# A change to a kernel

A Trainium2 kernel in raw Bass. Each change is traced through the code before it is run; then its result is given, and at the end why.

## The inputs

From the reference program:

~~~python
D_MODEL = 1024
BATCH = 1
SEQ = 256
DEPTH = 2
N_A_LAYERS = DEPTH // 2
N_B_LAYERS = DEPTH - N_A_LAYERS
HEAD_DIM = 64
N_HEADS_A = D_MODEL // HEAD_DIM
WIDTH_A = N_HEADS_A * HEAD_DIM
DECAY_LORA = 64
ICLR_LORA = 64
N_HEADS_B = D_MODEL // HEAD_DIM
WIDTH_B = N_HEADS_B * HEAD_DIM
MOBA_BLOCK = 256
MOBA_TOPK = 3
QUERY_CHUNK = 16
ROPE_THETA = 500000.0
ROPE_DIM = HEAD_DIM // 4
RMS_EPS = 1e-6
GN_EPS = 64e-5
NEG = -1e30
DEPTH_2 = 1
N_META = 16
EPS = 1e-6
BLOCK = 128
D_RNN = D_MODEL
RG_BLOCKS = 8
RG_BS = D_RNN // RG_BLOCKS
CONV_W = 4
RG_C = 8.0
MLA_HEADS = 16
Q_LORA = 384
KV_LORA = 256
QK_NOPE = 64
QK_ROPE = 32
V_DIM = 64
ROPE_BASE = 10000.0
PEER_HEADS = 8
PEER_NKEYS = 128
PEER_EXPERTS = PEER_NKEYS * PEER_NKEYS
PEER_QDIM = 256
PEER_TOPK = 16
IN_SIZES = (D_RNN, D_RNN, Q_LORA, KV_LORA, QK_ROPE, D_MODEL, D_MODEL)
IN_SPLITS = tuple(int(s) for s in np.cumsum(IN_SIZES)[:-1])
D_IN = int(sum(IN_SIZES))
_drawn_inputs = setup_inputs
def setup_inputs(seed=0):
    out = dict(first_inputs(seed))
    for name, value in second_inputs(seed + 1).items():
        if name != "x":
            out[name + "_2"] = value
    return out
def setup_inputs(seed=0):
    import zlib
    import numpy as np
    out = dict(_drawn_inputs(seed))
    spreads = {}
    factors = {'gn_w_a': 3.192,
     'gn_b_a': 3.029,
     'norm_kv': 5.745,
     'k_norm': 6.43,
     'norm_b': 5.958,
     'q_norm_b': 8.0,
     'norm1_g_2': 15.472,
     'rg_ba_2': 64.0,
     'rg_bx_2': 64.0,
     'q_norm_g_2': 34.015,
     'kv_norm_g_2': 41.901,
     'norm2_g_2': 121.979,
     'final_g_2': 183.979,
     'conv_b_2': 8.0}
    for name, (base, spread) in spreads.items():
        noise = np.random.default_rng([zlib.crc32(name.encode()), seed]).standard_normal(out[name].shape)
        drawn = base * np.exp(spread * noise) if base else spread * noise
        out[name] = jnp.asarray(drawn.astype(out[name].dtype))
    for name, factor in factors.items():
        out[name] = (out[name] * factor).astype(out[name].dtype)
    return out
~~~

## The kernel

This version passes the check below. Parts that the changes do not touch are left out, as marked.

~~~python
from contextlib import ExitStack
import numpy as np
import concourse.bass as bass
from concourse import mybir
F32 = mybir.dt.float32
U32 = mybir.dt.uint32
ALU = mybir.AluOpType
ACT = mybir.ActivationFunctionType
AX = mybir.AxisListType
P = 128
D = 1024
KT = D // P
T = 256
NM = 16
S = NM + T
TT = T // P
# ... lines 17 to 31 left out
def weight_slots():
    out = [("lora", 2 * KT * LORA)]
    for name in ("k", "v", "r", "g"):
        out += [((name, half, kp), SLOT) for half in range(2) for kp in range(KT // 2)]
    out += [(("out_a", m), SLOT) for m in range(KT)]
    out += [(("kb", m), SLOT) for m in range(KT)] + [(("qb", m), SLOT) for m in range(KT)]
    out += [(("vb", half, kp), SLOT) for half in range(2) for kp in range(KT // 2)]
    out += [(("gateb", m), SLOT) for m in range(KT)]
# ... lines 40 to 55 left out
CONST_WIDTHS = [
    ("ident", P), ("ones", P), ("iota", TOPK), ("headones", P), ("rotate", P), ("cum_in", P), ("cum_ex", P), ("carry", 2),
# ... lines 58 to 76 left out
def constants():
# ... lines 78 to 90 left out
    put("rotate", rot)
# ... lines 92 to 123 left out
def pack_weights(w):
# ... lines 125 to 135 left out
    def rows(m, half, kp):
        return tiles(m[kp * 2 * P:(kp + 1) * 2 * P, half * 512:(half + 1) * 512])
# ... lines 138 to 143 left out
    wide = {
        "k": a[:, ak:ak + D], "v": a[:, av:av + D], "r": a[:, :D], "g": a[:, ag:ag + D], "vb": kv[:, D:],
    }
    panels = {
        "out_a": w["w_out_a"][0], "kb": kv[:, :D], "qb": wb[:, :D], "gateb": wb[:, D:], "out_b": w["w_out_b"][0],
# ... lines 149 to 154 left out
    for key, width in weight_slots():
        if key == "lora":
            m = np.concatenate([tiles(a[:, D:D + LORA]), tiles(a[:, aad:aad + LORA])], 1)
        elif key[0] == "kr":
            m = tiles(np.tile(kr[:, swap] if key[1] else kr, (1, 4)))
        elif key[0] == "vm":
            m = tiles(ukv_v[:, key[1] * 512:(key[1] + 1) * 512])
        elif key[0] == "qr":
            m = np.concatenate([panel(uq_a, key[1]), panel(uq_b, key[1])], 1)
        elif key[0] in wide:
# ... lines 165 to 171 left out
        self.handle, self.count = handle, 0
# ... lines 173 to 178 left out
class Core:
    def __init__(self, nc, ctx):
# ... lines 181 to 185 left out
        self.banks = [ctx.enter_context(nc.psum_tensor(f"bank{i}", [P, 512], F32)) for i in range(8)]
        self.bank_full = [Signal(self.sem(f"bank{i}_full")) for i in range(8)]
        self.bank_free = [Signal(self.sem(f"bank{i}_free")) for i in range(8)]
        self.slot_loaded = [self.sem(f"slot{i}_loaded") for i in range(RING)]
        self.weights_used = Signal(self.sem("weights_used"))
        self.chain = {e: Signal(self.sem(f"{e}_chain")) for e in ("act", "dve", "pool")}
        self.bank_at = {}
# ... lines 193 to 197 left out
    def sem(self, name):
        return self.ctx.enter_context(self.nc.semaphore(name))
    def counted(self, name):
        return Signal(self.sem(name))
    def sbuf(self, name, width):
        return self.ctx.enter_context(self.nc.sbuf_tensor(name, [P, width], F32))
    def claim(self, pe, key, b=None):
        if b is None:
            b = self.next_bank
            self.next_bank = (b + 1) % 8
        n = self.bank_full[b].count
        if n:
            pe.wait_ge(self.bank_free[b].handle, n)
        self.bank_at[key] = (b, n + 1)
        self.bank_full[b].count += 1
        return self.banks[b]
    def full(self, key):
        return self.bank_full[self.bank_at[key][0]].handle, 1
    def filled(self, eng, key):
        b, n = self.bank_at[key]
        eng.wait_ge(self.bank_full[b].handle, n)
        return self.banks[b]
    def free(self, key):
        return self.bank_free[self.bank_at[key][0]].handle, 1
    def copied(self, eng, key):
        b, n = self.bank_at[key]
        eng.wait_ge(self.bank_free[b].handle, n)
    def weights(self, pe, key):
        n = self.slot_no[key]
        pe.wait_ge(self.slot_loaded[n % RING], 16 * (n // RING + 1))
        return self.ring[n % RING]
    def used_by(self, key, bank_key):
        b, n = self.bank_at[bank_key]
        self.slot_freed[self.slot_no[key]] = (self.bank_full[b].handle, n)
    def used_now(self, key):
        handle, one = self.weights_used.up()
        self.slot_freed[self.slot_no[key]] = (handle, self.weights_used.count)
        return handle, one
# ... lines 236 to 253 left out
def cst_of(g):
    def part(name, a=0, b=None):
        at, w = CONST_AT[name]
        return g.cst[:, at + a:at + (w if b is None else b)]
    return part
# ... lines 259 to 263 left out
def time_mix(nc, core, g):
    claim, full, filled, free, copied, link = core.claim, core.full, core.filled, core.free, core.copied, core.link
# ... lines 266 to 298 left out
    gate_sigmoid, key_squares, norms, scaled = sig("gate_sigmoid"), sig("key_squares"), sig("norms"), sig("scaled")
# ... lines 300 to 302 left out
    with nc.Block() as block:
        @block.tensor
        def _(pe):
# ... lines 306 to 311 left out
            slot = core.weights(pe, "lora")
            for n, name in enumerate(("w", "a")):
                bank = claim(pe, ("lora", name))
                for k in range(KT):
                    pe.wait_ge(mixed.handle, n * KT + k + 1)
                    w = slot[:, (n * KT + k) * LORA:(n * KT + k + 1) * LORA]
                    mm = nc.tensor.matmul(bank[0:LORA, 0:T], w, mix[name][:, k, :], start=k == 0, stop=k == KT - 1)
                mm.then_inc(*full(("lora", name)))
            core.used_by("lora", ("lora", "a"))
# ... lines 321 to 331 left out
            def project(n, name):
                pe.wait_ge(mixed.handle, 2 * KT + n + 1)
                for half in range(2):
                    banks = [claim(pe, (name, t, half)) for t in range(TT)]
                    for kp in range(KT // 2):
                        key = (name, half, kp)
                        slot = core.weights(pe, key)
                        for t in range(TT):
                            for i in range(2):
                                k = 2 * kp + i
                                mm = nc.tensor.matmul(banks[t][:, :], mix[name][:, k, t * P:(t + 1) * P],
                                                      slot[:, i * 512:(i + 1) * 512], start=k == 0, stop=k == KT - 1)
                            if kp == KT // 2 - 1:
                                mm.then_inc(*full((name, t, half)))
                        if kp < KT // 2 - 1:
                            mm.then_inc(*core.used_now(key))
                        else:
                            core.used_by(key, (name, TT - 1, half))
            for n, name in enumerate(("k", "v", "r")):
                project(n, name)
# ... lines 352 to 365 left out
            project(3, "g")
            for t in range(TT):
                for n, (name, src) in enumerate(zip(turn_names, (KK, R, K, A))):
                    pe.wait_ge(scaled.handle, 4 * t + n + 1)
                    for quad in range(2):
                        key = ("turn", name, t, quad)
                        bank = claim(pe, key)
                        for i in range(4):
                            j = 4 * quad + i
                            mm = nc.tensor.transpose(bank[:, i * P:(i + 1) * P], tok(src, t)[:, j * P:(j + 1) * P], cst("ident"))
                        mm.then_inc(*full(key))
            for quad in range(2):
                copied(pe, ("turn", "b", TT - 1, quad))
# ... lines 379 to 471 left out
            for t in range(TT):
                pe.wait_ge(y_ready.handle, t + 1)
                for quad in range(2):
                    key = ("turn", "y", t, quad)
                    bank = claim(pe, key)
                    for i in range(4):
                        j = 4 * quad + i
                        mm = nc.tensor.transpose(bank[:, i * P:(i + 1) * P], tok(A, t)[:, j * P:(j + 1) * P], cst("ident"))
                    mm.then_inc(*full(key))
            for quad in range(2):
                copied(pe, ("turn", "y", TT - 1, quad))
            for m in range(KT):
                key = ("out_a", m)
                slot = core.weights(pe, key)
                bank = claim(pe, key)
                for k in range(KT):
                    mm = nc.tensor.matmul(bank[:, 0:T], slot[:, k * P:(k + 1) * P], kT[:, k, :], start=k == 0, stop=k == KT - 1)
                mm.then_inc(*full(key))
                core.used_by(key, key)
        @block.scalar
        def _(act):
# ... lines 493 to 531 left out
            for half in range(2):
                for t in range(TT):
                    bank = filled(act, ("g", t, half))
                    nc.scalar.activation(tok(G, t)[:, half * 512:(half + 1) * 512], bank[:, :], ACT.Sigmoid)\
                      .then_inc(*gate_sigmoid.up())
# ... lines 537 to 551 left out
            for quad in range(2):
                filled(act, ("turn", "b", TT - 1, quad))
# ... lines 554 to 594 left out
        def _(dve):
# ... lines 596 to 657 left out
            for half in range(2):
                for t in range(TT):
                    key = ("g", t, half)
                    dve.wait_ge(gate_sigmoid.handle, 2 * half + t + 1)
# ... lines 662 to 680 left out
            def prepare(t):
                extra, gate = tok(K, t), tok(G, t)
# ... lines 683 to 689 left out
                lk(nc.vector.tensor_tensor(extra, extra, gate, ALU.mult))
                lk(nc.vector.tensor_tensor(gate, gate, rows[0], ALU.mult))
# ... lines 692 to 716 left out
                    for grp in range(4):
                        at = slice(4 * grp, 4 * grp + 4)
                        if lev < 6:
                            key = ("dx", c, lev, grp)
                            bank = filled(dve, key)
                            nc.vector.copy_predicated(X[:, at, :], level("level", lev), tiles(bank[:, :], P)).then_inc(*free(key))
                        key = ("dt", c, lev, grp)
                        bank = filled(dve, key)
                        nc.vector.copy_predicated(XT[:, at, :], level("level_t", lev), tiles(bank[:, :], P)).then_inc(*free(key))
                    if c == 1 and lev == 2:
                        centre(0)
                    if c == 1 and lev == 4:
                        vary(0)
                    if (c, lev) in ((0, 3), (1, 1)):
                        prepare(1 - c)
                if c == 0:
                    bank = filled(dve, "state")
                    copied(dve, "carry")
                    nc.vector.tensor_tensor(tiles(state, HD), tiles(bank[:, :], HD), head_bcast(carry, KT), ALU.mult)\
                      .then_inc(*state_ready.up())
                    dve.wait_ge(state_ready.handle, 1)
                    dve.sem_inc(*free("state"))
                if c == 1:
                    finish_y(0)
            centre(1)
            vary(1)
            finish_y(1)
            for t in range(TT):
                key = ("turn", "y", t, 0)
                bank = filled(dve, key)
                nc.vector.tensor_copy(turned["y"][:, 0:4, t * P:(t + 1) * P], tiles(bank[:, :], P)).then_inc(*free(key))
            for m in range(KT):
                key = ("out_a", m)
                bank = filled(dve, key)
                nc.vector.tensor_tensor(x[:, m, :], x[:, m, :], bank[:, 0:T], ALU.add).then_inc(*free(key))
        @block.gpsimd
        def _(pool):
            nc.gpsimd.memset(g.eps[:, 0:1], RMS_EPS)
            nc.gpsimd.memset(g.eps[:, 1:2], GN_EPS).then_inc(*g.eps_set.up())
            pool.wait_ge(g.eps_set.handle, 1)
            filled(pool, "ss_a")
            nc.gpsimd.memset(unit[13][LORA:LORA + 1, 0:2 * T], 1.0).then_inc(*ones_set.up())
            pool.wait_ge(ones_set.handle, 1)
            pool.wait_ge(scaled.handle, 1)
            for n in range(2):
                pool.dma_start(rows[n], g.row(3 + n)).then_inc(*g.rows_reloaded.dma())
        @block.sync
        def _(sp):
            for n in range(2):
                at = slice(n * KT * S // 2, (n + 1) * KT * S // 2)
                sp.dma_start(g.res[:, at], g.res_in[:, at]).then_inc(*g.x_loaded[n].dma())
            first = 2 * P
            sp.dma_start(g.cst[:, 0:first], g.cst_in[:, 0:first]).then_inc(*g.ones_loaded.dma())
            sp.dma_start(g.vec, g.vec_in).then_inc(*g.vec_loaded.dma())
            core.load_weights(sp, g.stream, 1)
            sp.dma_start(lora2[0:LORA + 1, :], g.low2_in).then_inc(*g.lora_loaded.dma())
            core.load_weights(sp, g.stream, RING)
            sp.dma_start(g.cst[:, first:], g.cst_in[:, first:]).then_inc(*g.cst_loaded.dma())
            for n in range(3):
                sp.dma_start(rows[n], g.row(n)).then_inc(*g.rows_loaded.dma())
            core.load_weights(sp, g.stream, core.slot_no[("out_a", KT - 1)] + 1 + RING)
def moba(nc, core, g):
    claim, full, filled, free, copied, link = core.claim, core.full, core.filled, core.free, core.copied, core.link
    cst, vec = cst_of(g), vec_of(g)
    unit = [core.arena[:, 2048 * i:2048 * (i + 1)] for i in range(16)]
    x = tiles(g.res, S)[:, :, NM:]
    rstd = g.wide[:, 0:T]
    squares, xn = tiles(unit[15], T), {"kb": tiles(unit[0], T), "qb": tiles(unit[1], T)}
    rotated = {"kb": unit[2], "qb": unit[3]}
    V, gate = unit[4], unit[5]
    raw, sq = {"kb": unit[6], "qb": unit[7]}, {"kb": unit[8], "qb": unit[9]}
    scratch = unit[10]
    PT, SC = core.arena[:, 6 * 2048:9 * 2048], core.arena[:, 12 * 2048:15 * 2048]
    O, OT = unit[10], tiles(unit[11], T)
    row_max, den = g.small[:, 0:2 * H], g.small[:, 2 * H:4 * H]
    W3 = 3 * P
    def sig(name):
        return core.counted("b_" + name)
    normed, k_scaled, q_scaled = sig("normed"), sig("k_scaled"), sig("q_scaled")
    head_squares = {"kb": sig("k_squares"), "qb": sig("q_squares")}
# ... lines 797 to 802 stand in the diff
        @block.tensor
        def _(pe):
            pe.wait_ge(g.squared_b.handle, KT)
            bank = claim(pe, "ss_b")
            for j in range(KT):
                mm = nc.tensor.matmul(bank[:, 0:T], cst("ones"), squares[:, j, :], start=j == 0, stop=j == KT - 1)
            mm.then_inc(*full("ss_b"))
            def project(name, src, p):
                key = (name, "pair", p)
                bank = claim(pe, key)
# ... lines 813 to 819 stand in the diff
                    if m % 2 == 0:
                        mm.then_inc(*core.used_now((name, m)))
                mm.then_inc(*full(key))
                core.used_by((name, 2 * p + 1), key)
            def head_sums(name, p):
                pe.wait_ge(head_squares[name].handle, p + 1)
                key = (name, "sum", p)
                bank = claim(pe, key)
                nc.tensor.matmul(bank[:, :], cst("headones"), pair(sq[name], p), start=True, stop=True).then_inc(*full(key))
            def rotate(name, p):
                pe.wait_ge(scaled[name].handle, p + 1)
                key = (name, "rot", p)
                bank = claim(pe, key)
# ... lines 833 to 841 stand in the diff
                    key = ("vb", half, kp)
                    slot = core.weights(pe, key)
                    for t in range(TT):
                        for i in range(2):
                            k = 2 * kp + i
                            mm = nc.tensor.matmul(banks[t][:, :], xn["kb"][:, k, t * P:(t + 1) * P],
                                                  slot[:, i * 512:(i + 1) * 512], start=k == 0, stop=k == KT - 1)
                        if kp == KT // 2 - 1:
                            mm.then_inc(*full(("vb", t, half)))
                    if kp < KT // 2 - 1:
# ... lines 852 to 869 stand in the diff
            def turn(h):
                pe.wait_ge(probs.handle, h + 1)
                key = ("pt_b", h)
                bank = claim(pe, key, 3 + h % 2)
                for i in range(3):
                    mm = nc.tensor.transpose(bank[:, i * P:(i + 1) * P], SC[:, h * W3 + i * P:h * W3 + (i + 1) * P], cst("ident"))
                mm.then_inc(*full(key))
            def weigh(h):
                copied(pe, ("pt_b", h))
                key = ("o_b", h // 4)
                if h % 4 == 0:
                    claim(pe, key, 6 + h // 4 % 2)
                bank = core.banks[core.bank_at[key][0]]
                pt = PT[:, h * W3:(h + 1) * W3]
                out = [bank[:, (4 * t + h % 4) * HD:(4 * t + h % 4 + 1) * HD] for t in range(2)]
                v = [V[:, t * D + h * HD:t * D + (h + 1) * HD] for t in range(2)]
                nc.tensor.matmul(out[0], pt[:, 0:P], v[0], start=True, stop=True)
                nc.tensor.matmul(out[1], pt[:, P:2 * P], v[0], start=True, stop=False)
# ... lines 888 to 894 stand in the diff
                        pe.wait_ge(rotated_up.handle, 4 + i // 4 + 1)
# ... lines 896 to 905 stand in the diff
                    for i in range(4):
                        j = 4 * quad + i
                        mm = nc.tensor.transpose(bank[:, i * P:(i + 1) * P], O[:, t * D + j * P:t * D + (j + 1) * P], cst("ident"))
                    mm.then_inc(*full(key))
            copied(pe, ("turn", "o_b", TT - 1, 1))
            for m in range(KT):
                key = ("out_b", m)
                slot = core.weights(pe, key)
                bank = claim(pe, key)
                for k in range(KT):
                    mm = nc.tensor.matmul(bank[:, 0:T], slot[:, k * P:(k + 1) * P], OT[:, k, :], start=k == 0, stop=k == KT - 1)
                mm.then_inc(*full(key))
                core.used_by(key, key)
        @block.scalar
        def _(act):
            bank = filled(act, "ss_b")
            nc.scalar.activation(rstd, bank[:, 0:T], ACT.Sqrt, bias=g.eps[:, 0:1], scale=1.0 / D).then_inc(*free("ss_b"))
            def take(name, p):
                bank = filled(act, (name, "pair", p))
                nc.scalar.activation(pair(sq[name], p), bank[:, :], ACT.Square).then_inc(*head_squares[name].up())
                nc.scalar.activation(pair(raw[name], p), bank[:, :], ACT.Copy).then_inc(*free((name, "pair", p)))
            def root(name, p):
                bank = filled(act, (name, "sum", p))
                nc.scalar.activation(pair(sq[name], p), bank[:, :], ACT.Sqrt, bias=g.eps[:, 0:1], scale=1.0 / HD)\
# ... lines 930 to 947 stand in the diff
                act.wait_ge(masked.handle, h + 1)
                for t in range(2):
                    at = slice(h * W3, h * W3 + P) if t == 0 else slice(h * W3 + P, (h + 1) * W3)
                    n = 2 * h + t
                    ins = nc.scalar.activation(SC[:, at], SC[:, at], ACT.Exp, bias=row_max[:, n:n + 1], scale=MOBA_SCALE,
                                               accum_out=den[:, n:n + 1])
                ins.then_inc(*probs.up())
            def keep(h):
                bank = filled(act, ("pt_b", h))
                nc.scalar.activation(PT[:, h * W3:(h + 1) * W3], bank[:, 0:W3], ACT.Copy).then_inc(*free(("pt_b", h)))
            for i in range(H + 2):
                if i < H:
# ... lines 960 to 965 stand in the diff
        @block.vector
        def _(dve):
            def lk(ins):
                link(dve, "dve", ins)
            copied(dve, "ss_b")
            lk(nc.vector.reciprocal(rstd, rstd))
            for name, gain_of in (("kb", "norm_kv"), ("qb", "norm_b")):
                for j in range(KT):
                    ins = nc.vector.scalar_tensor_tensor(out=xn[name][:, j, :], in0=x[:, j, :], scalar=vec(gain_of, j), in1=rstd,
                                                         op0=ALU.mult, op1=ALU.mult)
                    ins.then_inc(*normed.up())
            def scale(name, p):
                copied(dve, (name, "sum", p))
                lk(nc.vector.reciprocal(pair(sq[name], p), pair(sq[name], p)))
                nc.vector.scalar_tensor_tensor(out=pair(raw[name], p), in0=pair(raw[name], p), scalar=vec(gain[name]),
                                               in1=pair(sq[name], p), op0=ALU.mult, op1=ALU.mult).then_inc(*scaled[name].up())
            def turn(name, p):
                bank = filled(dve, (name, "rot", p))
                cos, sin = (cst(n).unsqueeze(1).to_broadcast([P, 2, T]) for n in ("cos_b", "sin_b"))
                dve.wait_ge(scaled[name].handle, p + 1)
                nc.vector.tensor_tensor(tiles(pair(scratch, p), T), tiles(pair(raw[name], p), T), cos, ALU.mult)
                lk(nc.vector.tensor_tensor(tiles(pair(rotated[name], p), T), tiles(bank[:, :], T), sin, ALU.mult))
                nc.vector.tensor_tensor(pair(rotated[name], p), pair(rotated[name], p), pair(scratch, p), ALU.add)\
# ... lines 989 to 1004 stand in the diff
                for t in range(2):
                    at = slice(0, P) if t == 0 else slice(P, W3)
                    width = P * (t + 1)
                    ins = nc.vector.tensor_tensor_reduce(
                        out=SC[:, h * W3 + at.start:h * W3 + at.stop], in0=bank[:, at], in1=cst("mask_b", t * T, t * T + width),
                        scale=1.0, scalar=-3e38, op0=ALU.add, op1=ALU.max, accum_out=row_max[:, 2 * h + t:2 * h + t + 1])
                ins.then_inc(*free(("s_b", h)))
                copied(dve, ("s_b", h))
                m = row_max[:, 2 * h:2 * h + 2]
                nc.vector.tensor_scalar(m, m, -MOBA_SCALE, None, ALU.mult).then_inc(*masked.up())
            def keep(h):
                bank = filled(dve, ("pt_b", h))
                nc.vector.tensor_copy(PT[:, h * W3:(h + 1) * W3], bank[:, 0:W3]).then_inc(*free(("pt_b", h)))
            def divide(n):
                bank = filled(dve, ("o_b", n))
                dve.wait_ge(probs.handle, 4 * n + 4)
                part = den[:, 8 * n:8 * n + 8]
                lk(nc.vector.reciprocal(part, part))
                for t in range(2):
                    ins = nc.vector.tensor_tensor(
                        tiles(O[:, t * D + 4 * n * HD:t * D + 4 * (n + 1) * HD], HD), tiles(bank[:, t * T:(t + 1) * T], HD),
                        part[:, t::2].unsqueeze(2).to_broadcast([P, 4, HD]), ALU.mult)
                ins.then_inc(*o_ready.up())
                dve.wait_ge(o_ready.handle, n + 1)
                dve.sem_inc(*free(("o_b", n)))
            for i in range(H + 4):
                if i < H:
                    mask(i)
                if 2 <= i < H + 2 and (i - 2) % 2 == 0:
# ... lines 1034 to 1041 stand in the diff
                    nc.vector.tensor_tensor(OT[:, 4 * quad:4 * quad + 4, t * P:(t + 1) * P], tiles(bank[:, :], P), at, ALU.mult)\
                      .then_inc(*free(key))
            for m in range(KT):
                key = ("out_b", m)
                bank = filled(dve, key)
                nc.vector.tensor_tensor(x[:, m, :], x[:, m, :], bank[:, 0:T], ALU.add).then_inc(*free(key))
        @block.sync
        def _(sp):
            core.load_weights(sp, g.stream, core.slot_no[("out_b", KT - 1)] + 1 + RING)
def second_mix(nc, core, g):
    claim, full, filled, free, copied, link = core.claim, core.full, core.filled, core.free, core.copied, core.link
    cst, vec = cst_of(g), vec_of(g)
    taken = [0]
    def carve(width):
        taken[0] += width
        return core.arena[:, taken[0] - width:taken[0]]
    res = tiles(g.res, S)
    x = res[:, :, NM:]
    N1 = tiles(carve(KT * S), S)
    overlay = taken[0]
    T1, XRP, XC, AA, UU, T2 = carve(KT * S), carve(KT * (S + 4)), carve(KT * S), carve(KT * S), carve(KT * S), carve(KT * S)
    XR = tiles(XRP, S + 4)
    CQ, CKV = tiles(carve(QT * T), T), tiles(carve(CT * S), S)
    KN = tiles(carve(KT * S), S)
    VT, VM = carve(TT * D), carve(D)
    QN, QR, KR = carve(KT * T), carve(4 * T), carve(S)
    GR = carve(KT * T)
    PM = core.arena[0:NM, taken[0]:taken[0] + H * T]
    Y, RGW = carve(KT * T), carve(2 * KT * P)
    first_share = [core.arena[:, taken[0] + m * T:taken[0] + (m + 1) * T] for m in range(5)]
    CQ_flat = core.arena[:, overlay + 5 * KT * S + KT * (S + 4):][:, 0:QT * T]
    share = first_share + [CQ_flat[:, m * T:(m + 1) * T] for m in range(3)]
    SGW = [g.wide[:, n * T:(n + 1) * T] for n in range(4)]
    KEYS = (NM + P, S)
    SW = sum(KEYS)
    SC = core.arena[:, overlay:overlay + H * SW]
    PT = core.arena[:, overlay + H * SW:overlay + H * (SW + 3 * P)]
    SG = core.arena[:, overlay + KT * T:overlay + 2 * KT * T]
    ST = core.arena[:, overlay + 2 * KT * T:overlay + 3 * KT * T]
    O, OT = [g.rows[0], g.rows[1]], tiles(QN, T)
    rstd, q_dev, kv_dev = g.wide[:, 0:S], g.wide[:, S:S + T], g.wide[:, S + T:2 * S + T]
    row_max, den = g.small[:, 0:2 * H], g.small[:, 2 * H:4 * H]
    decay, lam_t = g.small[:, 64:72], [g.small[:, 72 + 8 * n:80 + 8 * n] for n in range(5)]
    lam = g.vec[:, VEC_AT["lam"][0]:VEC_AT["lam"][0] + KT]
    def sig(name):
        return core.counted("c_" + name)
    normed, rgw_loaded, lam_exp, lam_in, decay_ready = (
        sig(n) for n in ("normed", "rgw_loaded", "lam_exp", "lam_in", "decay"))
    q_squared, kv_squared, q_normed, kv_normed = sig("q_squared"), sig("kv_squared"), sig("q_normed"), sig("kv_normed")
    padded, convolved, gated, log_decay, tanh_done, one_less, roots, rnn_ready = (
        sig(n) for n in ("padded", "convolved", "gated", "log_decay", "tanh", "one_less", "roots", "rnn"))
    kr_ready, qr_ready, masked, probs, o_ready = sig("kr"), sig("qr"), sig("masked"), sig("probs"), sig("o")
    gate_sigmoid, mixed_ready = sig("gate_sigmoid"), sig("mixed")
    with nc.Block() as block:
        @block.tensor
        def _(pe):
            pe.wait_ge(g.squared_c.handle, KT)
            bank = claim(pe, "ss_c")
            for j in range(KT):
                mm = nc.tensor.matmul(bank[:, 0:S], cst("ones"), g.squares_c[:, j, :], start=j == 0, stop=j == KT - 1)
            mm.then_inc(*full("ss_c"))
            def panel(name, m, src, kt, width, first=0, bank=None, last=True, cols=P, at=0):
                if bank is None:
                    bank = claim(pe, (name, m))
                slot = core.weights(pe, (name, m))
                for k in range(kt):
                    if (name, m) == ("cq", 0):
                        pe.wait_ge(normed.handle, k + 1)
                    mm = nc.tensor.matmul(bank[:, first:first + width], slot[:, at + k * cols:at + (k + 1) * cols], src[:, k, :],
                                          start=k == 0, stop=k == kt - 1)
                return mm
            tokens = N1[:, :, NM:]
            for m in range(QT):
                panel("cq", m, tokens, KT, T).then_inc(*full(("cq", m)))
                core.used_by(("cq", m), ("cq", m))
            for m in range(CT):
                panel("ckv", m, N1, KT, S).then_inc(*full(("ckv", m)))
                core.used_by(("ckv", m), ("ckv", m))
            for m in range(2):
                panel("kr", m, N1, KT, S).then_inc(*full(("kr", m)))
                core.used_by(("kr", m), ("kr", m))
# ... lines 1123 to 1132 left out
            for m in range(KT):
                panel("xr", m, N1, KT, S).then_inc(*full(("xr", m)))
                core.used_by(("xr", m), ("xr", m))
            pe.wait_ge(kv_normed.handle, 1)
            for m in range(KT):
                panel("kn", m, CKV, CT, S).then_inc(*full(("kn", m)))
                core.used_by(("kn", m), ("kn", m))
            parts = ((0, NM), (NM, P), (NM + P, P))
            for half in range(2):
                slot = core.weights(pe, ("vm", half))
                for n, (at, count) in enumerate(parts):
                    key = ("vm", n, half)
                    bank = claim(pe, key)
                    for k in range(CT):
                        mm = nc.tensor.matmul(bank[0:count, :], CKV[:, k, at:at + count], slot[:, k * 512:(k + 1) * 512],
                                              start=k == 0, stop=k == CT - 1)
                    mm.then_inc(*full(key))
                core.used_by(("vm", half), ("vm", 2, half))
# ... lines 1151 to 1159 left out
            for m in range(KT):
                panel("qn", m, CQ, QT, T).then_inc(*full(("qn", m)))
                core.used_by(("qn", m), ("qn", m))
            for m in range(H // 4):
# ... lines 1164 to 1166 left out
                core.used_by(("qr", m), ("qr", m))
            for m in range(KT):
                panel("gr", m, tokens, KT, T).then_inc(*full(("gr", m)))
                core.used_by(("gr", m), ("gr", m))
# ... lines 1171 to 1183 left out
            def turn(h):
# ... lines 1185 to 1194 left out
                bank = core.banks[core.bank_at[key][0]]
# ... lines 1196 to 1199 left out
            def weigh(h):
# ... lines 1201 to 1205 left out
                bank = core.banks[core.bank_at[key][0]]
# ... lines 1207 to 1222 left out
            for i in range(H + 4):
# ... lines 1224 to 1227 left out
                if i >= 4:
# ... lines 1229 to 1231 left out
                    if i % 2 == 0:
                        pe.wait_ge(rnn_ready.handle, 1)
                        panel("rnn", m, tiles(GR, T), KT, T, bank=claim(pe, key, 2)).then_inc(*core.used_now(key))
                    else:
                        panel("gx", m, tokens, KT, T, first=T, bank=core.banks[2]).then_inc(*full(key))
                        core.used_by(("gx", m), key)
            for quad in range(2):
                for t in range(TT):
                    key = ("turn", "o_c", t, quad)
                    pe.wait_ge(o_ready.handle, 2 * (quad + 1))
                    bank = claim(pe, key)
                    for i in range(4):
                        j = 4 * quad + i
# ... lines 1245 to 1247 left out
            for m in range(KT):
                key = ("att", m)
                bank = claim(pe, key)
                panel("att", m, OT, KT, T, bank=bank).then_inc(*core.used_now(key))
                panel("ga", m, tokens, KT, T, first=T, bank=bank).then_inc(*full(key))
                core.used_by(("ga", m), key)
            pe.wait_ge(mixed_ready.handle, KT)
            for m in range(KT):
                panel("mix", m, tiles(Y, T), KT, T).then_inc(*full(("mix", m)))
                core.used_by(("mix", m), ("mix", m))
        @block.scalar
        def _(act):
# ... lines 1260 to 1321 left out
            for i in range(H + 5):
                if 3 <= i < H + 3:
                    keep(i - 3)
                if i >= 6 and i % 2 == 0:
# ... lines 1326 to 1329 left out
                    nc.scalar.activation(SGW[m % 4], bank[:, T:2 * T], ACT.Sigmoid).then_inc(*gate_sigmoid.up())
                if i < H:
                    exps(i)
            for m in range(KT):
                bank = filled(act, ("att", m))
                nc.scalar.activation(SG[:, m * T:(m + 1) * T], bank[:, T:2 * T], ACT.Sigmoid).then_inc(*gate_sigmoid.up())
# ... lines 1336 to 1339 left out
        def _(dve):
# ... lines 1341 to 1350 left out
            banks = [filled(dve, ("kr", m)) for m in range(2)]
            lk(nc.vector.tensor_tensor(AA[:, 0:S], banks[1][:, 0:S], cst("sin_m"), ALU.mult))
            dve.sem_inc(*free(("kr", 1)))
            nc.vector.tensor_tensor(KR, banks[0][:, 0:S], cst("cos_m"), ALU.mult).then_inc(*free(("kr", 0)))
# ... lines 1355 to 1371 left out
            for part in range(2):
                copied(dve, ("xr", 4 * part + 3))
                for k in range(4):
                    for j in range(4 * part, 4 * part + 4):
# ... lines 1376 to 1439 left out
            def divide(n):
                bank = filled(dve, ("o_c", n))
                part = den[:, 8 * n:8 * n + 8]
                lk(nc.vector.reciprocal(part, part))
                for t in range(TT):
                    ins = nc.vector.tensor_tensor(
                        tiles(O[t][:, 4 * n * HD:4 * (n + 1) * HD], HD), tiles(bank[:, t * T:(t + 1) * T], HD),
                        part[:, t::2].unsqueeze(2).to_broadcast([P, 4, HD]), ALU.mult)
# ... lines 1448 to 1450 left out
            for i in range(H + 5):
                if i < H:
                    mask(i)
                if i >= 6 and i % 2 == 0:
                    m = (i - 6) // 2
                    dve.wait_ge(gate_sigmoid.handle, m + 1)
# ... lines 1457 to 1461 left out
            for quad in range(2):
                for t in range(TT):
                    key = ("turn", "o_c", t, quad)
                    bank = filled(dve, key)
                    nc.vector.tensor_copy(OT[:, 4 * quad:4 * quad + 4, t * P:(t + 1) * P], tiles(bank[:, :], P)).then_inc(*free(key))
            for m in range(KT):
                key = ("att", m)
                at = slice(m * T, (m + 1) * T)
                dve.wait_ge(gate_sigmoid.handle, KT + m + 1)
# ... lines 1471 to 1482 left out
def experts(nc, core, g):
    claim, full, filled, free, copied, link = core.claim, core.full, core.filled, core.free, core.copied, core.link
# ... lines 1485 to 1519 left out
    seat, turn_no, before = [], [], []
    order, uses, latest = list(range(len(free_now))), [0] * len(places), [None] * len(places)
    for i in range(N * TOPK):
        if i == TURNED:
            order = [len(free_now)] + order
        if i == LATER:
            order = list(range(len(free_now) + 1, len(places))) + order
# ... lines 1527 to 1556 left out
    with nc.Block() as block:
        @block.tensor
        def _(pe):
# ... lines 1560 to 1568 left out
            def query(m):
                key = ("wq", m)
                slot = core.weights(pe, key)
                bank = take(key)
                for k in range(KT):
                    if m == 0:
                        pe.wait_ge(normed.handle, k + 1)
                    mm = nc.tensor.matmul(bank[:, 0:T], slot[:, k * P:(k + 1) * P], n2[:, k, :], start=k == 0, stop=k == KT - 1)
                mm.then_inc(*full(key))
                core.used_by(key, key)
# ... lines 1579 to 1587 left out
            def turn(name, src, t):
                for quad in range(2):
                    key = ("turn", name, t, quad)
                    bank = take(key)
                    for i in range(4):
                        mm = nc.tensor.transpose(bank[:, i * P:(i + 1) * P], src[:, 4 * quad + i, t * P:(t + 1) * P], cst("ident"))
# ... lines 1594 to 1609 left out
            for n, (h, t) in enumerate(UNITS):
# ... lines 1611 to 1613 left out
                for q in range(PAIRS):
                    for k in (2 * q, 2 * q + 1):
# ... lines 1616 to 1619 left out
                        for b in range(2):
                            mm = nc.tensor.matmul(core.banks[2 * t + b][:, :], diag[i % ND], value_half(i, b),
# ... lines 1622 to 1629 left out
        def _(act):
# ... lines 1631 to 1640 left out
            def turn(name, dst, t):
                for quad in range(2):
                    key = ("turn", name, t, quad)
                    bank = filled(act, key)
                    nc.scalar.activation(dst[:, t * D + quad * 512:t * D + (quad + 1) * 512], bank[:, :], ACT.Copy)\
# ... lines 1646 to 1703 left out
        def _(dve):
# ... lines 1705 to 1761 left out
            def add_up(t):
                dve.wait_ge(used.handle, (t + 1) * HP * TOPK)
                copied(dve, ("turn", "x", t, 1))
                for b in range(2):
                    at = half(R, t)[:, b * 512:(b + 1) * 512]
                    nc.vector.tensor_tensor(at, at, core.banks[2 * t + b][:, :], ALU.add).then_inc(*summed.up())
# ... lines 1768 to 1842 left out
        core = Core(nc, ctx)
# ... lines 1844 to 1897 left out
~~~

## The check

Each version is built for the chip and then run in the instruction-level simulator with its race detector on. The run must end, and the outputs must be finite and agree with the reference within bounds. A version can fail by a data race, a semaphore race, a deadlock, NaN or inf, wrong values, a read of memory that it has not written, or a refusal by the build. The simulator fills memory that was never written with NaN and refuses most reads of bytes that still belong to an earlier tile. The race detector takes semaphore waits and drains, with what follows from them, as order. Queue order serves between TensorE's matmuls and transposes, except in the row-tile case below; on another engine it does not order a compute instruction's write after an earlier compute instruction's read, whatever the distance. It also counts as data races, when nothing orders them, two engines on one PSUM bank and 32-partition quadrant, reads included; two matmuls from different row tiles of one tiling mode into one bank and quadrant; and two Pool instructions in which different Q7 cores both read or both write the same 16 partitions, the cores being counted from each operand's start partition. A wait on an engine's compute instruction covers its earlier compute instructions. Most reads of SBUF or PSUM bytes last written under another tensor's name are refused, padding included.

## Change 1, to the kernel above

~~~diff
--- before.py
+++ after.py
@@ -797,6 +797,7 @@
     scaled = {"kb": k_scaled, "qb": q_scaled}
     rotated_up, gate_sigmoid, masked, probs, o_ready = sig("rotated"), sig("gate_sigmoid"), sig("masked"), sig("probs"), sig("o")
     gain = {"kb": "k_norm", "qb": "q_norm"}
+    GATE_AT = list(range(13)) + [14, 16, 17]
     def pair(ap, p):
         return ap[:, p * 512:(p + 1) * 512]
     with nc.Block() as block:
@@ -813,7 +814,7 @@
                 for m in (2 * p, 2 * p + 1):
                     slot = core.weights(pe, (name, m))
                     for k in range(KT):
-                        if m == 0 and name != "gateb":
+                        if m == 0:
                             pe.wait_ge(normed.handle, (KT if name == "qb" else 0) + k + 1)
                         mm = nc.tensor.matmul(bank[:, (m % 2) * T:(m % 2 + 1) * T], slot[:, k * P:(k + 1) * P], src[:, k, :],
                                               start=k == 0, stop=k == KT - 1)
@@ -833,9 +834,13 @@
                 nc.tensor.matmul(bank[:, :], cst("rotate"), pair(raw[name], p), start=True, stop=True).then_inc(*full(key))
             for p in range(4):
                 project("kb", xn["kb"], p)
+                if p:
+                    head_sums("kb", p - 1)
             for p in range(4):
                 project("qb", xn["qb"], p)
-                head_sums("kb", p)
+                head_sums(*(("qb", p - 1) if p else ("kb", 3)))
+                if p:
+                    rotate("kb", p - 1)
             for half in range(2):
                 banks = [claim(pe, ("vb", t, half)) for t in range(TT)]
                 for kp in range(KT // 2):
@@ -852,18 +857,30 @@
                         mm.then_inc(*core.used_now(key))
                     else:
                         core.used_by(key, ("vb", TT - 1, half))
-                for p in range(4):
-                    if half == 0:
-                        head_sums("qb", p)
-                    else:
-                        rotate("kb", p)
-            for p in range(4):
-                project("gateb", xn["qb"], p)
-                rotate("qb", p)
+                    if (half, kp) == (0, 1):
+                        head_sums("qb", 3)
+                        rotate("kb", 3)
+                    elif (half, kp) in ((0, 2), (0, 3), (1, 0), (1, 1)):
+                        rotate("qb", 2 * half + kp - (0 if half else 2))
+            def gate_part(n):
+                p, m, part = n // 4, n // 2, n % 2
+                key = ("gateb", "pair", p)
+                if n % 4 == 0:
+                    claim(pe, key, (5, 2)[p % 2])
+                bank = core.banks[core.bank_at[key][0]]
+                slot = core.weights(pe, ("gateb", m))
+                for k in range(part * KT // 2, (part + 1) * KT // 2):
+                    mm = nc.tensor.matmul(bank[:, (m % 2) * T:(m % 2 + 1) * T], slot[:, k * P:(k + 1) * P], xn["qb"][:, k, :],
+                                          start=k == 0, stop=k == KT - 1)
+                if n % 4 == 1:
+                    mm.then_inc(*core.used_now(("gateb", m)))
+                if n % 4 == 3:
+                    mm.then_inc(*full(key))
+                    core.used_by(("gateb", m), key)
             def scores(h):
                 j, q = h // 2, HD * (h % 2)
                 key = ("s_b", h)
-                bank = claim(pe, key, h % 3)
+                bank = claim(pe, key, h % 2)
                 qT, kT = tiles(rotated["qb"], T)[q:q + HD, j, :], tiles(rotated["kb"], T)[q:q + HD, j, :]
                 nc.tensor.matmul(bank[:, 0:P], qT[:, 0:P], kT[:, 0:P], start=True, stop=True)
                 nc.tensor.matmul(bank[:, P:W3], qT[:, P:T], kT, start=True, stop=True).then_inc(*full(key))
@@ -888,7 +905,7 @@
                 mm = nc.tensor.matmul(out[1], pt[:, 2 * P:W3], v[1], start=False, stop=True)
                 if h % 4 == 3:
                     mm.then_inc(*full(key))
-            copied(pe, ("vb", 1, 1))
+            part = 0
             for i in range(H + 3):
                 if i < H:
                     if i % 4 == 0:
@@ -896,10 +913,15 @@
                     scores(i)
                 if 2 <= i < H + 2:
                     turn(i - 2)
+                if i == 3:
+                    copied(pe, ("vb", 1, 1))
                 if i >= 3:
                     weigh(i - 3)
-            for t in range(TT):
-                for quad in range(2):
+                if i in GATE_AT:
+                    gate_part(part)
+                    part += 1
+            for quad in range(2):
+                for t in range(TT):
                     key = ("turn", "o_b", t, quad)
                     pe.wait_ge(o_ready.handle, 2 * (quad + 1))
                     bank = claim(pe, key)
@@ -930,18 +952,18 @@
                   .then_inc(*free((name, "sum", p)))
             for p in range(4):
                 take("kb", p)
+                if p:
+                    root("kb", p - 1)
             for p in range(4):
                 take("qb", p)
-                root("kb", p)
+                root(*(("qb", p - 1) if p else ("kb", 3)))
+            root("qb", 3)
             for half in range(2):
                 for t in range(TT):
                     bank = filled(act, ("vb", t, half))
                     nc.scalar.activation(V[:, t * D + half * 512:t * D + (half + 1) * 512], bank[:, :], ACT.Copy)\
                       .then_inc(*free(("vb", t, half)))
-                if half == 0:
-                    for p in range(4):
-                        root("qb", p)
-            for p in range(4):
+            def open_gate(p):
                 bank = filled(act, ("gateb", "pair", p))
                 nc.scalar.activation(pair(gate, p), bank[:, :], ACT.Sigmoid).then_inc(*gate_sigmoid.up())
             def exps(h):
@@ -960,6 +982,9 @@
                     exps(i)
                 if i >= 2 and (i - 2) % 2:
                     keep(i - 2)
+                if i in (4, 8, 12):
+                    open_gate(i // 4 - 1)
+            open_gate(3)
             for m in range(KT):
                 copied(act, ("out_b", m))
                 nc.scalar.activation(g.squares_c[:, m, :], tiles(g.res, S)[:, m, :], ACT.Square).then_inc(*g.squared_c.up())
@@ -989,16 +1014,16 @@
                   .then_inc(*rotated_up.up())
                 dve.wait_ge(rotated_up.handle, rotated_up.count)
                 dve.sem_inc(*free((name, "rot", p)))
+            def weigh_gate(p):
+                dve.wait_ge(gate_sigmoid.handle, p + 1)
+                bank = filled(dve, ("gateb", "pair", p))
+                nc.vector.tensor_tensor(pair(gate, p), bank[:, :], pair(gate, p), ALU.mult).then_inc(*free(("gateb", "pair", p)))
             for p in range(4):
                 scale("kb", p)
             for p in range(4):
                 scale("qb", p)
-            for p in range(4):
                 turn("kb", p)
             for p in range(4):
-                dve.wait_ge(gate_sigmoid.handle, p + 1)
-                bank = filled(dve, ("gateb", "pair", p))
-                nc.vector.tensor_tensor(pair(gate, p), bank[:, :], pair(gate, p), ALU.mult).then_inc(*free(("gateb", "pair", p)))
                 turn("qb", p)
             def mask(h):
                 bank = filled(dve, ("s_b", h))
@@ -1034,8 +1059,11 @@
                     keep(i - 2)
                 if i >= 4 and (i - 4) % 4 == 3:
                     divide((i - 4) // 4)
-            for t in range(TT):
-                for quad in range(2):
+                if i in (5, 9, 13):
+                    weigh_gate(i // 4 - 1)
+            weigh_gate(3)
+            for quad in range(2):
+                for t in range(TT):
                     key = ("turn", "o_b", t, quad)
                     bank = filled(dve, key)
                     at = tiles(gate, T)[:, 4 * quad:4 * quad + 4, t * P:(t + 1) * P]
~~~

### Trace

1. The hunks, in order.
 - `GATE_AT` is added: 13 + 3 = 16 trip numbers.
 - In `project`, the `gateb` exclusion is dropped from the `normed` wait.
 - On PE, `head_sums` and `rotate` move by one trip and into the `vb` loop. `gate_part` replaces the `gateb` projection, on banks 5 and 2. `scores` goes from three banks to `h % 2`. The `vb` wait moves to `i == 3`. The `o_b` turns run quad first.
 - On ACT, `root` moves to match, and `open_gate` goes into the head loop.
 - On DVE, `turn("kb", p)` joins the `scale("qb", p)` loop, `weigh_gate` runs at trips 5, 9, 13 and once after the loop, and the OT loop runs quad first.

2. `normed`: `project` is now called only for `kb` and `qb`. `gate_part` reads `xn["qb"]`, and PE already waited for normed 16 at `qb`, m = 0, k = 7. Closed.

3. Do the moved sums and rotations meet a bank cycle? The rotating claims, numbered from `ss_b` = 0, are: 1 kb pair 0; 2 and 3 pair 1, sum 0; up to 7 kb sum 2; 8 qb pair 0; 9 kb sum 3; 10 to 12 qb pair 1, qb sum 0, kb rot 0; 13 to 15; 16 to 18; 19 and 20 vb half 0; 21 qb sum 3; 22 kb rot 3; 23 and 24 qb rot 0, 1; 25 and 26 vb half 1; 27 and 28 qb rot 2, 3. Each claim waits for the one eight before it.
 - Claim 20 needs kb rot 0 freed. DVE frees it after `scale("qb", 0)`, whose sum is claim 11.
 - Claim 26 needs kb rot 2, which needs qb sum 2, claim 17.
 - Claim 27 needs vb (0,0). ACT copies that after `root("qb", 3)`, whose sum was issued at (0,1).
 Every dependency points backward. The index `2 * half + kp - (0 if half else 2)` gives 0, 1, 2, 3. The open `vb` groups share no bank with the rotations among them (19 to 24 are distinct mod 8).

4. `rotated_up` still rises kb first (1 to 4), then qb (5 to 8), so `pe.wait_ge(rotated_up.handle, 4 + i // 4 + 1)` keeps its meaning.
 PT covers units 6 to 8, over `raw` and `sq["kb"]`. Each `keep` follows PE `turn`, which follows `probs`, then `masked`. DVE issues `mask` after all of its `turn`s, and their self-waits have passed. Closed.

5. `gate_part`: n = 0 at i = 0 claims bank 5 and does k = 0..3 of m = 0. n = 1 does k = 4..7 and signals `used_now`. n = 2 and 3 do m = 1, signalling `full` at i = 3. n = 4 claims bank 2 at i = 4, n = 8 bank 5 at i = 8, n = 12 bank 2 at i = 12; n = 13, 14, 15 fall at i = 14, 16, 17.
 Does an intervening start clear a half-done sum? As the Trainium skill's PSUM page states, a first matmul clears bits only in its own bank and quadrants. The others use banks 0, 1, 3, 4, 6, 7, and m = 1 starts after m = 0 is complete. The sums survive.

6. Does a gate claim deadlock? i = 8 needs `weigh_gate(0)` at DVE trip 5, which needs `open_gate(0)` at ACT trip 4 and the full mark from PE trip 3. i = 12 needs DVE trip 9, ACT trip 8, PE trip 7. `weigh_gate(2)` at 13 needs ACT 12 and PE 11. `open_gate(3)` needs PE 17. DVE trip 19 needs `weigh(15)` from PE 18. No cycle appears.
 `scores(i)` waits for `mask(i - 2)`, already reachable. With `h % 2`, even heads (rows 0 to 63) keep bank 0 and odd heads bank 1, so row tiles do not mix in one bank.

7. `gateb` slots are used in stream order, m = 0 to 7, even m released by `used_now` and odd m by `used_by`. The body of `load_weights` is left out; the release keys are all set before the sync block is traced. `V` is first read by `weigh(0)` at i = 3, after `copied(pe, ("vb", 1, 1))`. That ACT copy is the last of four, so its wait covers the others.

8. The quad-first turns: quad 0 reads O columns 0 to 511, written by `divide(0)` and `divide(1)`; `o_ready` 2 covers both. Quad 1 waits for 4. The final `copied(pe, ("turn", "o_b", TT - 1, 1))` still names the last turn. Holds.

9. Who orders `gate` before the DVE read in the OT loop? `weigh_gate(p)` writes `pair(gate, p)` on DVE, signalling only `free(("gateb", "pair", p))`. The OT loop reads `tiles(gate, T)[:, 4 * quad:4 * quad + 4, ...]` on the same engine, so quad 0 takes pairs 0, 1 and quad 1 takes pairs 2, 3. Pairs 0 to 2 were written at trips 5, 9, 13, and `dve.wait_ge(o_ready.handle, n + 1)` in `divide(3)` at trip 19 covers them.
 Pair 3 is written after the loop, beyond that wait. Before the quad 1, t = 0 read, DVE waits only through `filled(dve, key)`, on PE transposes. Those waited for `o_ready` 4, signalled by `divide(3)` before `weigh_gate(3)`. No `lk` and no `copied` follows `weigh_gate(3)`. The Trainium skill's VectorE page says the drain does not make a same-engine read-after-write safe. It also reports that one intervening operation removed the measured staleness, and two OT operations intervene; but the stated check takes waits and drains as order, not queue distance.
 The removed DVE block had `turn("qb", p)` with its `rotated_up` wait after the gate product, which used to cover it.

10. Can the bank rotation close it by accident? If one of the first three turn claims falls on bank 2, `claim` waits for `weigh_gate(3)`'s free, and `filled` passes the order back to DVE. Those claims are numbers 29 to 31. They reach bank 2 only if `next_bank` on entry to `moba` is 3, 4 or 5. The count of claims in `time_mix` is left out in part, so the entry value cannot be formed. No deliberate line closes the pair.

11. The other moved DVE and ACT work adds no space and no new memory name, and its operands are of the kinds already used. The gate bank read by ACT and then DVE is ordered by `gate_sigmoid`.

12. One place stays open: the DVE write of `pair(gate, 3)` and the DVE read in quad 1, ordered only if the rotation happens to land on bank 2. Values, deadlock and bank use otherwise hold. The forecast is a data race on `gate`, with real doubt because of the unseen bank count.

Verdict before the run: it fails with a data race (chance of passing: 45 in 100).

### Result

The version passed the check. It also gave the right result on a Trainium2 chip.

## Why change 1 passed

A near version deadlocked:

~~~text
DeadlockException: Deadlock detected!
simulate(): machine quiescent with 22 timeline(s) still parked — deadlock:
  core 0 I-2926: parked on SemWait { wait: SyncWait { sync_type: semaphore, id: 113, ant_name: Some("bank5_free"), wait_mode: sem_ge_imm, wait_value: Some(36), wait_reg: None }, receive_overhead_ns: 12 }
  core 0 I-3324: parked on SemWait { wait: SyncWait { sync_type: semaphore, id: 164, ant_name: Some("b_masked"), wait_mode: sem_ge_imm, wait_value: Some(6), wait_reg: None }, receive_overhead_ns: 8 }
[cut]
~~~

From that version to this one:

~~~diff
--- before.py
+++ after.py
@@ -867,5 +867,5 @@
                 key = ("gateb", "pair", p)
                 if n % 4 == 0:
-                    claim(pe, key, 5)
+                    claim(pe, key, (5, 2)[p % 2])
                 bank = core.banks[core.bank_at[key][0]]
                 slot = core.weights(pe, ("gateb", m))
@@ -881,5 +881,5 @@
                 j, q = h // 2, HD * (h % 2)
                 key = ("s_b", h)
-                bank = claim(pe, key, h % 3)
+                bank = claim(pe, key, h % 2)
                 qT, kT = tiles(rotated["qb"], T)[q:q + HD, j, :], tiles(rotated["kb"], T)[q:q + HD, j, :]
                 nc.tensor.matmul(bank[:, 0:P], qT[:, 0:P], kT[:, 0:P], start=True, stop=True)
~~~

The easiest place to break was the gate's bank claim inside the head loop. Pair p claims at PE trips 0, 4, 8, 12; DVE releases pairs 0 to 2 at trips 5, 9, 13, after `mask(i)`.

In the near version every pair claimed bank 5. At trip 4 pair 1 waited for `weigh_gate(0)`, which sits behind `mask(5)`; that needs `scores(5)`, which PE issues after this same claim. The message fits: I-2926, likely PE, parks on `bank5_free` 36, and I-3324, likely ACT's `exps(5)`, on `b_masked` 6. The other parked timelines are cut.

`claim(pe, key, (5, 2)[p % 2])` sends pair 1 to bank 2. The claim at trip 8 then needs the release at DVE trip 5, and that at trip 12 the release at trip 9; both depend only on earlier PE trips. Giving bank 2 to the gate is matched by `bank = claim(pe, key, h % 2)`, which keeps scores on banks 0 and 1. The rule comes from the code: `claim` waits on an in-order queue for a release that must not depend on work queued behind it.

The read of `gate` pair 3 also passed. Whether a bank 2 claim ordered it is not shown.

The trace in hindsight. The forecast was wrong. Step 10 left the order through bank 2 open, and step 12 carried it into the verdict. Step 9 said "the stated check takes waits and drains as order, not queue distance". The check's explicit denial, "whatever the distance", is about a write after an earlier read; this pair is a read after an earlier write.

The code puts both quad 0 products between `weigh_gate(3)` and the first read of pair 3, and the Trainium skill's VectorE page reports that one intervening operation removed the measured stale read. Step 9 quoted that and then set it aside. It is a measurement, not a guarantee.

Step 10's count is right: 29 rotating claims, 0 to 28, so the turns are 29 to 32, and an entry of 3, 4 or 5 puts bank 2 among the first three. Left open, it could not support a fault. Step 6 correctly closed the cycle that the near version met. The alleged fault on pair 3 was not reported in the passing version.

To carry over. When a change interleaves work on a fixed PSUM bank with a loop, compare the trip that reclaims the bank with the trip on the other engine that frees it, including what that engine must finish first. For a same-engine read after a write off TensorE, follow the waits and drains and what follows from them, rotating bank claims included, before forecasting a race; the operations between the two are not order for the check.
